# A change to a kernel

A Trainium2 kernel in Tile. Each change is traced through the code before it is run; then its result is given, and at the end why.

## The reference

~~~python
import numpy as np
def setup_inputs():
    m, k, n = 4096, 4096, 4096
    return {
        "a": np.random.randn(m, k).astype(np.float32),
        "b": np.random.randn(k, n).astype(np.float32),
        "bias": np.random.randn(n).astype(np.float32),
    }
def reference(a: np.ndarray, b: np.ndarray, bias: np.ndarray) -> np.ndarray:
    return np.tanh(np.matmul(a, b) + bias)
import numpy as _np_drawn
_drawn = setup_inputs
def setup_inputs():
    _np_drawn.random.seed(43460892)
    return _drawn()
~~~

## The kernel

This version passes the check below. Parts that the changes do not touch are left out, as marked.

~~~python
from contextlib import ExitStack
import concourse.bass as bass
import concourse.tile as tile
from concourse import mybir
from concourse._compat import with_exitstack
from concourse.bass import ds
P = 128
QP = 32
NB = 512
NCW = 2 * NB
T = 16
TB = 4
TP = T // 2
PLAIN = 3
WARM = 8
fp32 = mybir.dt.float32
fp16 = mybir.dt.float16
bf16 = mybir.dt.bfloat16
ADD = mybir.AluOpType.add
SUB = mybir.AluOpType.subtract
MUL = mybir.AluOpType.mult
TANH = mybir.ActivationFunctionType.Tanh
COPY = mybir.ActivationFunctionType.Copy
PRODUCTS = {
    0: ("m2", "s2", "b11"),
    2: ("m5", "s5", "b22"),
    4: ("m3", "a11", "d3"),
    5: ("m1", "s1", "d1"),
    6: ("m4", "a22", "d4"),
    8: ("m6", "s6", "e6"),
    10: ("m7", "s7", "e7"),
}
SLOTS = 7
LEAD = 3
FIRST = {0: 6, 2: 0, 4: 4, 5: 5, 6: 2, 8: 8, 10: 10}
LAST = (ds(0, 384), ds(384, 128))
TWICE = {1: ("m3", "m4"), 2: ("m3", "m4"), 3: ("m3", "m4")}
TWO = {"m3": ("a11", "d3", "c", 0), "m4": ("a22", "d4", "d", 1), "m6": ("s6", "e6", "w", None),
       "m2": ("s2", "b11", "z", None), "m5": ("s5", "b22", "d", None), "m7": ("s7", "e7", "d", None)}
STREAMED = (1,)
STREAM = ((1, 1), (0, 0), "d3", "d4", "d1", "e7", "e6")
FOUR = ((0, 0), "t1", (1, 0), "t2", "t3", (1, 1), "t4")
ADDED = {
    2: {("m2", "t3"): (-8, -4), ("m6", "t3"): (3, 6)},
    3: {("m2", "t3"): (-12, -10), ("m6", "t3"): (2, 5)},
}
STAGED = {2: (-6, -3, 0, 2, 5, 7), 3: (-8, -6, -4, 1, 4, 7)}
ASIDE = {2: (-9, -7, -5, -2, 4, 6), 3: (-12, -7, -10, -2, 6, 4)}
SAVED = {2: (-8, -5, -4, -2, -1, 1, 3, 5)}
SPARED = (1,)
S6_AT = 2
AWAY = {"m5": -14, "m7": -3}
FORMED = (10, 11, 12, 13), (15, 16, 17, 18)
AHEAD = (), ("a21", "a11")
KEPT_AT = {
    ("m5", "t1"): -7, ("m5", "t3"): -6, ("m5", "t2"): -1, ("m5", "t4"): 1,
    ("m7", "t1"): -4, ("m7", "t2"): 2, ("m7", "t3"): 3, ("m7", "t4"): 4,
}
FOURS = {2: 2, 3: 2}
CAST = {3: (-106, -103, -100, -97, -94, -91, -88, -85, -82, -79, -76, -73, -70, -67, -64, -61)}
BACK = {
    ("m4", "t3"): 5, ("m3", "t3"): 12, ("m7", "t3"): 1,
    ("b12", 0): 12, ("b12", 1): 12, ("b21", 0): 18, ("b21", 1): 18,
    ("b11", 0): 6, ("e6", 0): 2, ("e6", 1): 8, ("m5", "t3"): 12,
}
PLACE = {
    "m3": {"s2": 0, "s5": 1, "s1": 2, "s6": 3, "s7": 0},
    "m4": {"s2": 1, "s5": 2, "s1": 0, "s6": 3, "s7": 1},
    "m6": {"s2": 0, "s5": 2, "s1": 1, "s6": 3, "s7": 2},
}
OVER = {"e6": (0, 1), "e7": (1, 0)}
OVER_FOUR = {"t3": (0, 1)}
HALF = (ds(0, NB // 2), ds(NB // 2, NB // 2))
QUADS = ("a11", "a12", "a21", "a22")
SUMS = {
    "s2": ("a21", "a22", SUB), "s5": ("a12", "a11", SUB), "s1": ("a22", "a11", SUB),
    "s6": ("s2", "s1", ADD), "s7": ("s1", "s5", SUB),
}
ORDER = "ABCCBAABCCBAABCCBAABCCBA"
ROWS = {"A": (0, 1), "B": (2, 3), "C": (4, 5)}
CTILES = (("e7_2", "e6_2"), ("e7_3", "e6_3"))
# ... lines 82 to 89 left out
):
    nc = tc.nc
    M, K = a.shape
    K2, N = b.shape
    assert (M, K, K2, N) == (4096, 4096, 4096, 4096)
    NC = N // NCW
    NP = M // (2 * P)
    KQ = K // 4
    singles = ctx.enter_context(tc.tile_pool(name="singles", bufs=1))
    bops = ctx.enter_context(tc.tile_pool(name="bops", bufs=1))
    quads = ctx.enter_context(tc.tile_pool(name="quads", bufs=2))
    sums = ctx.enter_context(tc.tile_pool(name="sums", bufs=2))
    spare = ctx.enter_context(tc.tile_pool(name="spare", bufs=1))
    wide = ctx.enter_context(tc.tile_pool(name="wide", bufs=8))
    temps = ctx.enter_context(tc.tile_pool(name="temps", bufs=2))
    outs = ctx.enter_context(tc.tile_pool(name="outs", bufs=3))
    halves = ctx.enter_context(tc.tile_pool(name="halves", bufs=1))
    psum = ctx.enter_context(tc.tile_pool(name="psum", bufs=1, space=bass.MemoryType.PSUM))
    dram = ctx.enter_context(tc.tile_pool(name="dram", bufs=1, space=bass.MemoryType.DRAM))
    ctx.enter_context(tc.manual_schedule())
    def tt(out_, in0, in1, op):
        nc.vector.tensor_tensor(out=out_, in0=in0, in1=in1, op=op)
    zeros = singles.tile([P, NB // 2], fp16, name="zeros")
    idle = bops.tile([P, NB], fp16, name="idle", tag="d4_3")
    ident = singles.tile([P, P], fp16, name="ident")
    scratch = [dram.tile([P, 4, T, P], fp16, name=f"scratch_{i}") for i in range(NP)]
    def bank(n, s, what):
        two = items[n][2] is not None
        if what == "w":
            return banks[5 + 2 * (n % 2)]
        if what == "z":
            return banks[4 + 2 * (n % 2) + (s if two else 0)]
        return banks[(0 if what == "d" else 2) + (s if two else n % 2)]
    items = []
    for c in range(NC):
        order = list(range(NP)) if c % 2 == 0 else list(range(NP - 1, -1, -1))
        duo = tuple(order[:2])
        if c > 0:
            items += [(c, duo, 0, True), (c, duo, 1, True)]
        items += [(c, (i,), None, False) for i in order[2 if c else PLAIN:-2]]
        duo = tuple(reversed(order[-2:]))
# ... lines 131 to 157 left out
    def beginning(n):
        return begins.get(items[n][0], len(items))
    def by_two(n, what):
        return what in twos.get(n, ())
    def again(n):
        return items[n][3]
    def stays(n):
        return n + 2 < len(items) and items[n + 2][3]
    def natural(n):
        c, pairs, part, _ = items[n]
        return not again(n) and (c == 0 or (c == 1 and pairs[0] not in early))
    def kept(n):
        c, pairs, part, _ = items[n]
        return natural(n) and (c == 1 or pairs[0] in early)
    nat, aset = {}, {}
    def load_nat(n, r):
        c, pairs, part, _ = items[n]
        for u in range(2):
            if n < LEAD:
                tl = wide.tile([P, 4, KQ // 2], fp16, name="nat", tag="wide")
# ... lines 178 to 183 left out
            elif part is None:
                tl = wide.tile([P, 2, KQ], fp16, name="nat", tag="wide")
# ... lines 186 to 191 left out
            else:
                tl = wide.tile([P, 4, KQ // 2], fp16, name="nat", tag="wide")
# ... lines 194 to 200 left out
    def quad(n, name):
        if name not in aset[n]:
            pool, tag = (wide, "wide") if (n, name) in guests else (quads, name)
            aset[n][name] = pool.tile([P, T, P], fp16, name=name, tag=tag)
        return aset[n][name]
# ... lines 206 to 218 left out
    def turn(n, name, u):
        c, pairs, part, _ = items[n]
        r, h = int(name[1]) - 1, int(name[2]) - 1
        src = nat[n, r, u].rearrange("P mb (b h k) -> P mb b h k", h=2, k=TB * QP)[:, :, :, h, :]
        if part is None and n >= LEAD:
            dst = quad(n, name)[:, :, ds(u * 2 * QP, 2 * QP)]
        else:
            dst = quad(n, name)[:, ds(u * TP, TP), :]
        transpose(dst, src, h == 0 and not part and not (u and n < LEAD))
    def stored(n, name):
        c, pairs, part, _ = items[n]
        i = QUADS.index(name)
        if part is None:
            return [(quad(n, name), scratch[pairs[0]][:, i, :, :])]
        return [
            (quad(n, name)[:, ds(s * TP, TP), :], scratch[p][:, i, ds(part * TP, TP), :])
            for s, p in enumerate(pairs)
        ]
    def keep(n, name):
        if kept(n):
            for here, there in stored(n, name):
                nc.sync.dma_start(out=there, in_=here)
    def fetch(n, name):
        for here, there in stored(n, name):
            nc.sync.dma_start(out=here, in_=there)
    turns = [0]
    early_fetch = set()
    def new_sum(shape, dt, name, n=None):
        pool = sums
        if n is None or not (by_two(n, "m6") or by_two(n - 2, "m6") or n in fours or items[n][0] in FOURS and (not again(n) or items[n][2] in SPARED) and n < beginning(n)):
            turns[0] += 1
            pool = spare if turns[0] % 3 == 0 else sums
        return pool.tile(shape, dt, name=name, tag="sum")
    def by_four(x):
        return x if len(x.shape) == 4 else x.rearrange("p (a b) m -> p a b m", b=TB)
    def asum(n, name, half=None):
        s = aset[n]
        over = {"s2": "a21", "s5": "a12", "s6": "a21", "s7": "a12"}.get(name)
        if name == "s1" and n in fours:
            over = "a11"
# ... lines 259 to 275 left out
    side = bops.tile([P, TB, NCW], fp16, name="side", tag="side")
    def new_bop(name, blk):
        if blk == 0 and name in ("b11", "e6"):
            bop[name, blk] = side[:, :, ds(0 if name == "b11" else NB, NB)]
        else:
            bop[name, blk] = bops.tile([P, TB, NB], fp16, name=f"{name}_{blk}", tag=f"{name}_{blk}")
        return bop[name, blk]
    cast = {}
    def cast_b(c, blk, h, j):
        cast[c, blk, h, j] = dram.tile([P, TB, NB], fp16, name=f"cast_{c}_{blk}_{h}_{j}")
        load_b(cast[c, blk, h, j], c, blk, h, j)
    def load_b(dst, c, blk, h, j, nt=TB):
        there = cast.get((c, blk, h, j))
        if there is not None and there is not dst:
            nc.gpsimd.dma_start(out=dst, in_=there)
# ... lines 291 to 300 left out
    def load_raw(name, c, blk):
        raw[name, blk] = wide.tile([P, TB, NB], fp16, name=name, tag="wide")
        nt = TB // 2 if c == 2 and name == "b21" else TB
        load_b(raw[name, blk], c, blk, *((0, 1) if name == "b12" else (1, 0)), nt)
    def load_op(name, c, blk):
        load_b(new_bop(name, blk), c, blk, *((0, 0) if name == "b11" else (1, 1)))
    def bsum(name, blk):
        x, y, op = {
            "d3": ("b12", "b22", ADD), "d1": ("b11", "b22", SUB), "d4": ("b11", "b21", ADD),
            "e6": ("b11", "b12", ADD), "e7": ("b21", "b22", ADD),
        }[name]
        x, y = (bop[i, blk] if (i, blk) in bop else raw[i, blk] for i in (x, y))
        tt(new_bop(name, blk), x, y, op)
    bias_bc = singles.tile([P, NCW], fp32, name="bias_bc")
    def load_bias(c):
        nb = NB if c == NC - 1 else NCW
        for n0 in range(0, NCW, nb):
            src = bias[ds(c * NCW + n0, nb)]
            nc.sync.dma_start(
                out=bias_bc[:, ds(n0, nb)],
                in_=bass.AP(tensor=src.tensor, offset=src.offset, ap=[[0, P], *src.ap]),
            )
    def bias_parts():
        x = bops.tile([2 * QP, 2, NB], fp32, name="x", tag="d1_1")
        parts = bops.tile([2 * QP, 3, NB], bf16, name="parts", tag="d4_1")
        pick = bops.tile([2 * QP, 2, P], bf16, name="pick", tag="e6_1")
        nc.vector.memset(idle, 0.0)
        nc.vector.memset(ident, 1.0)
        nc.vector.memset(x[:, 0], 0.0)
        nc.sync.dma_start(out=x[::QP, 0], in_=bias[:NCW].rearrange("(j n) -> j n", n=NB))
        nc.vector.memset(pick, 0.0)
        for j in range(2):
            nc.vector.memset(pick[ds(j * QP, 1), j], 1.0)
        return x, parts, pick
    def split_bias(i, x, parts, pick):
        if i == 0:
            nc.vector.tensor_scalar(
                out=parts[:, 0], in0=x[:, 0], scalar1=3e38, scalar2=-3e38,
                op0=mybir.AluOpType.min, op1=mybir.AluOpType.max,
            )
            tt(x[:, 1], x[:, 0], parts[:, 0], SUB)
        else:
            nc.vector.tensor_copy(parts[:, 1], x[:, 1])
            tt(parts[:, 2], x[:, 1], parts[:, 1], SUB)
    def spread_bias(x, parts, pick):
        ps = [psum.tile([P, NB], fp32, name="spread", tag=f"ps_{4 + j}") for j in range(2)]
        for i in range(3):
            for j in range(2):
                nc.tensor.matmul(ps[j], pick[:, j], parts[:, i], start=i == 0, stop=i == 2)
        for j in range(2):
            nc.scalar.copy(bias_bc[:, ds(j * NB, NB)], ps[j])
    state, asides = {}, {}
    def last_product(n, left, right):
        c, (pair,), part, _ = items[n]
        st = state[n, 0]
        for to, half, queue in ((st["v"], LAST[0], nc.sync), (st["w"], LAST[1], nc.scalar)):
            for t in range(T):
                nc.tensor.matmul(
                    to[:, half], aset[n][left][:, t, :], bop[right, t // TB][:, t % TB, half],
                    start=False, stop=t == T - 1, skip_group_check=True,
                )
            o = new_out()
# ... lines 363 to 393 left out
    def store(o, pair, r, c, j):
        nc.sync.dma_start(
            out=out[ds((2 * pair + r) * P, P), ds(c * NCW + j * NB, NB)], in_=o
        )
    def new_out():
        return outs.tile([P, NB], fp32, name="o", tag="o")
    def result(src, *where):
        o = new_out()
        nc.scalar.activation(o, src, TANH)
        store(o, *where)
    def after(n, s, what, st):
# ... lines 405 to 407 left out
        if what == "m2":
# ... lines 409 to 411 left out
            if by_two(n, "m4") and n not in firsts:
                st["ds"] = temps.tile([P, NB], fp32, name="ds", tag="ds")
# ... lines 414 to 416 left out
            st["s"] = temps.tile([P, NB], fp32, name="s", tag="sc")
# ... lines 418 to 426 left out
        elif what == "m3":
            if last:
                st["cs"] = temps.tile([P, NB], fp32, name="cs", tag="sc")
# ... lines 430 to 433 left out
            else:
                asides[pair] = [
                    tl[:, i]
                    for tl in (wide.tile([P, 2, NB], fp32, name="aside", tag="wide") for _ in range(2))
# ... lines 438 to 454 left out
        elif what == "m4":
            if last:
                st["ds"] = temps.tile([P, NB], fp32, name="ds", tag="ds")
# ... lines 458 to 478 left out
    lefts, rights, away = [], {}, {}
    def new_right(what, *names):
        for name in names:
            rights[what, name] = wide.tile([P, TP, NB // 2], fp16, name="g", tag="wide")
    def new_lefts():
        lefts[:] = [
            tl[:, ds(i * TP, TP)]
            for tl in (wide.tile([P, T, P], fp16, name="h", tag="wide") for _ in range(2))
            for i in range(2)
        ]
    def quarter(what, r, j, i):
        return bop[TWO[what][1], 2 * r + i][:, :, HALF[j]]
    def part_of(form, i):
        return form[i] if isinstance(form, list) else form[:, ds(i * TB, TB)]
    def four_right(what, name, to, made=None):
        for i in range(2):
            here = part_of(to, i)
            of = part_of(made, i) if made is not None else None
            if name == "t1":
                tt(here, quarter(what, 0, 1, i), quarter(what, 0, 0, i), SUB)
            elif name == "t2":
                tt(here, of, quarter(what, 1, 1, i), ADD)
            elif name == "t3":
                tt(here, quarter(what, 0, 1, i), quarter(what, 1, 1, i), ADD)
            else:
                tt(here, quarter(what, 1, 0, i), of, SUB)
    def kept_form(what, name):
        if name == "t3":
            four_right(what, name, [quarter(what, 0, 1, i) for i in range(2)])
        else:
            four_right(what, name, rights[what, name], rights.get((what, {"t2": "t1", "t4": "t2"}.get(name))))
    def twice_right(what, name):
        x, y, op = {
            "d1": ((0, 0), (1, 1), SUB), "d4": ((0, 0), (1, 0), ADD), "d3": ((0, 1), (1, 1), ADD),
            "e6": ((0, 0), (0, 1), ADD), "e7": ((1, 0), (1, 1), ADD),
        }[name]
        over = OVER.get(name)
        for i in range(2):
            if (what, name) in rights:
                to = rights[what, name][:, ds(i * TB, TB)]
            else:
                to = quarter(what, *over, i)
            tt(to, quarter(what, *x, i), quarter(what, *y, i), op)
    def move(what, c, out_, *names):
        for name, (r, j) in (OVER_FOUR if c in FOURS else OVER).items():
            if names and name not in names:
                continue
            if out_:
                away[what, c, name] = dram.tile([P, TP, NB // 2], fp16, name=f"away_{what}_{c}_{name}")
            for i in range(2):
                there = away[what, c, name][:, ds(i * TB, TB)]
                here = quarter(what, r, j, i)
                nc.sync.dma_start(*(there, here) if out_ else (here, there))
    def twice_left(n, what, name):
        left = TWO[what][0]
        which = {
            "s2": ((1, 0), (1, 1)), "s5": ((0, 1), (0, 0)), "s1": ((1, 1), (0, 0)),
            "s6": ((1, 0), (0, 0)), "s7": ((0, 1), (1, 1)),
        }[name]
        x, y = (
            by_four(aset[(n, partner[n])[i]][left])[:, ds(h * TP // TB, TP // TB)] for i, h in which
        )
        tt(by_four(lefts[PLACE[what][name]]), x, y, SUB)
    def twice_clear(n, what):
        where = TWO[what][2]
        for i, j in ((n, 1), (partner[n], 0)):
            nc.scalar.copy(bank(i, 0, where)[:, HALF[j]], zeros)
    def twice(n, what, group):
# ... lines 547 to 549 left out
        def one(to, left, right):
            over = OVER.get(right, right)
            for t in range(TP):
                if isinstance(left, str):
                    at = lefts[PLACE[what][left]][:, t]
                else:
                    at = by_four(aset[left[0]][left_])[:, left[1] * TP // TB + t // TB, t % TB]
                if (what, right) in rights:
                    bt = rights[what, right][:, t]
                else:
                    bt = quarter(what, *over, t // TB)[:, t % TB]
                nc.tensor.matmul(
                    to, at, bt, start=False, stop=t == TP - 1, skip_group_check=True
                )
            if what == "m6":
# ... lines 565 to 571 left out
        if group == 0:
            x = halves.tile([P, NB // 2], fp32, name="x", tag="x")
# ... lines 574 to 578 left out
        elif group == 1:
# ... lines 580 to 583 left out
            x = halves.tile([P, NB // 2], fp32, name="x", tag="x")
# ... lines 585 to 589 left out
        if group in (2, 4):
            one(q[:, HALF[1]], "s6", "e6")
        if group in (2, 3) and what != "m6":
            twice_after(n, what)
# ... lines 594 to 603 left out
    def twice_after(n, what):
        c, (pair,), part, _ = items[n]
        st = state[n, 0]
        if what == "m3":
            st["cs"] = temps.tile([P, NB], fp32, name="cs", tag="sc")
# ... lines 609 to 619 left out
    def put_form(c, name):
        forms[c, name] = dram.tile([P, TP, NB // 2], fp16, name=f"form_{c}_{STREAM.index(name)}")
        for i in range(2):
            here = ds(i * TB, TB)
            if isinstance(name, tuple):
                nc.gpsimd.dma_start(out=forms[c, name][:, here], in_=quarter("m6", *name, i))
        if not isinstance(name, tuple):
            stage = rights["m6", name] = rights["m4", ("d1", "d4", "d3")[STREAM.index(name) % 3]]
            twice_right("m6", name)
            nc.gpsimd.dma_start(out=forms[c, name], in_=stage)
            del rights["m6", name]
    staged = {}
    def new_form(what, name):
        forms[what, name] = dram.tile(
            [P, TP, NB // 2], fp16, name=f"form_{what}_{(*FOUR, (0, 1)).index(name)}"
        )
    def put_four(what, name):
# ... lines 637 to 643 left out
        if name in ("t1", "t3"):
            staged.clear()
            staged[what, name] = spare.tile([P, TP, NB // 2], fp16, name="stage", tag="sum")
            four_right(what, name, staged[what, name])
        else:
            stage = staged.pop((what, {"t2": "t1", "t4": "t2"}[name]))
            staged[what, name] = stage
            four_right(what, name, stage, stage)
        nc.gpsimd.dma_start(out=forms[what, name], in_=staged[what, name])
    def put_sum(what, name, add):
        if not add:
            new_form(what, name)
        x, y = (0, 1), (1, 1)
        for i in range(2):
            nc.gpsimd.dma_start(
                out=forms[what, name][:, ds(i * TB, TB)], in_=quarter(what, *(y if add else x), i),
                accum_op=ADD if add else mybir.AluOpType.bypass,
            )
    def put_block(c, name, blk):
        blocks[c, name, blk] = dram.tile([P, TB, NB], fp16, name=f"block_{c}_{name}_{blk}")
        nc.gpsimd.dma_start(out=blocks[c, name, blk], in_=bop[name, blk])
    def begin(c):
        queue.extend((c, name) for n in streams[c] for name in STREAM)
        for i in range(4):
            pull()
    def pull():
        if queue:
            c, name = queue.pop(0)
            pulled[0] += 1
            i = pulled[0] % 4
            pool, tag = (bops, f"e6_{i}") if i else (spare, "sum")
            rights["m6", name] = pool.tile([P, TP, NB // 2], fp16, name="form", tag=tag)
            nc.gpsimd.dma_start(out=rights["m6", name], in_=forms[c, name])
    def bring_block(c, name, blk):
        if (c, name, blk) not in blocks:
            what = {"b11": "m2", "e6": "m6"}[name]
            r, i = divmod(blk, 2)
            to = new_bop(name, blk)
            for j in range(2):
                nc.gpsimd.dma_start(
                    out=to[:, :, HALF[j]], in_=forms[what, (r, j)][:, ds(i * TB, TB)]
                )
            return
        nc.gpsimd.dma_start(out=new_bop(name, blk), in_=blocks[c, name, blk])
    owner = {}
    free, held, placed, left_count, homes, returned = [], {}, {}, [0], {}, []
    def pull_four():
        if queue and free:
            what, name = queue.pop(0)
            tag = held[what, name] = free.pop(0)
            pool = spare if tag == "sum" else bops
            rights[what, name] = pool.tile([P, TP, NB // 2], fp16, name="form", tag=tag)
            nc.gpsimd.dma_start(out=rights[what, name], in_=forms[what, name])
    def let_go(what, name):
        tag = held.pop((what, name))
        if returned and not queue and tag != "sum":
            bring_block(returned[0], tag[:-2], int(tag[-1]))
        else:
            free.append(tag)
        pull_four()
    def half_of(n, what, h):
        return by_four(aset[n][TWO[what][0]])[:, ds(h * TP // TB, TP // TB)]
    def place_for(n, what, name):
        first = {"v3": "v1", "v4": "v2"}.get(name)
        if first and n in fours:
            k = next(i for i in range(4) if owner.get(i) == (what, first))
        else:
            k = left_count[0] % 4
            left_count[0] += 1
        owner[k] = what, name
        placed[what, name] = lefts[k]
        return lefts[k]
    def left(n, what, name):
        of = {"v2": "v1", "v4": "v2"}.get(name)
        if of:
            assert (what, of) in owner.values()
# ... lines 720 to 729 left out
    def pair_of(n, what):
        return [bank(i, 0, homes.get(what, TWO[what][2])) for i in (n, n + 1)]
    def between(n, what):
        if n not in fours:
            return bank(n, 0, "w")[:, HALF[TWO[what][3]]]
        i, where, half = {
            "m4": (n, "w", 0), "m3": (n + 1, "w", 0), "m2": (n, "w", 1), "m5": (n + 1, "w", 1),
            "m6": (n, "c", 0), "m7": (n + 1, "c", 0),
        }[what]
        return bank(i, 0, where)[:, HALF[half]]
    def multiply(n, what, to, left_, right):
        for t in range(TP):
# ... lines 742 to 744 left out
            else:
                at = half_of(n + left_[0], what, left_[1])[:, t // TB, t % TB]
            if (what, right) in rights:
                bt = part_of(rights[what, right], t // TB)[:, t % TB]
            else:
                bt = quarter(what, *OVER_FOUR.get(right, right), t // TB)[:, t % TB]
            nc.tensor.matmul(to, at, bt, start=False, stop=t == TP - 1, skip_group_check=True)
        if what in ("m2", "m6"):
            let_go(what, right)
    def third(src, spread=False):
        if spread:
            x = new_out()[:, ds(0, NB // 2)]
        else:
            x = halves.tile([P, NB // 2], fp32, name="x", tag="x")
        nc.scalar.copy(x, src)
        return x
    def group0(n, what):
        p, q = pair_of(n, what)
        multiply(n, what, p[:, HALF[0]], (0, 0), (0, 0))
        nc.scalar.copy(p[:, HALF[1]], p[:, HALF[0]])
        multiply(n, what, between(n, what), "v1", "t1")
    def group1(n, what, spread=False):
        p, q = pair_of(n, what)
        multiply(n, what, p[:, HALF[0]], (0, 1), (1, 0))
        multiply(n, what, p[:, HALF[1]], "v2", "t2")
        nc.scalar.copy(q[:, HALF[0]], p[:, HALF[1]])
        x = third(between(n, what), spread)
        return (
            lambda: tt(p[:, HALF[1]], p[:, HALF[1]], x, ADD),
            lambda: tt(q[:, HALF[1]], q[:, HALF[0]], x, ADD),
        )
    def single(n, what, *numbers):
        p, q = pair_of(n, what)
        for i in numbers:
            if i == 3:
                multiply(n, what, p[:, HALF[1]], "v4", (1, 1))
            else:
                multiply(n, what, q[:, HALF[0]], *(("v3", "t3") if i == 7 else ((1, 1), "t4")))
    adds = {}
    def twice_four(n, what, group):
# ... lines 785 to 789 left out
        elif group == 2:
            single(n, what, 7, 3)
            adds[what][1]()
            twice_after(n, what)
        else:
            single(n, what, 4)
            if what == "m4":
                twice_after(n + 1, what)
    def four_clear(n, what):
        seed(n, TWO[what][2], 0)
        seed(n, "w", TWO[what][3])
    def whole(n, left_, right, parts=None, anew=False, steps=range(T)):
        at = by_four(aset[n][left_])
        for to, half in parts or ((bank(n, 0, "z"), ds(0, NB)),):
            for t in steps:
                nc.tensor.matmul(
                    to[:, half], at[:, t // TB, t % TB], bop[right, t // TB][:, t % TB, half],
                    start=anew and t == 0, stop=t == T - 1, skip_group_check=True,
                )
    def resident(what, name):
        if what == "m7" and name in ("t1", "t2"):
            j = ("t1", "t2").index(name)
            rights[what, name] = [side[:, :, ds(j * NB + i * NB // 2, NB // 2)] for i in range(2)]
        elif name != "t3":
            pool, tag = (bops, "e6_1") if (what, name) == ("m5", "t2") else (
                (sums if what == "m5" else spare), "sum"
            )
            rights[what, name] = pool.tile([P, TP, NB // 2], fp16, name="form", tag=tag)
        kept_form(what, name)
    def resident_at(k):
        for form, at in KEPT_AT.items():
            if at == k:
                resident(*form)
    def seed(n, where, half):
        nc.scalar.copy(bank(n, 0, where)[:, HALF[half]], zeros)
    def give_back(c, step):
        for (name, part), at in BACK.items():
            if at == step:
                if name in ("m3", "m4", "m5", "m7"):
                    move(name, c, False, part)
                elif name in ("b12", "b21"):
                    load_raw(name, c + 1, part)
                else:
                    bring_block(c, name, part)
    left_over = []
    def more():
        while left_over:
            left_over.pop(0)()
    def four(n):
        c = items[n][0]
        p, q, m = n, n + 1, n + 2
        first, last = n == begins[c], m == len(items)
        leave = m not in fours and not last
        homes.update({"m5": "d", "m6": "w", "m7": "d"})
        pair = {i: items[i][1][0] for i in (p, q)}
        st = {i: state.setdefault((i, 0), {}) for i in (p, q)}
        def forms_at(k):
            if first:
                resident_at(k)
        def step(k):
            if leave:
                give_back(c, k)
        def one_whole(what, i, steps=range(T)):
            _, left_, right = next(v for v in PRODUCTS.values() if v[0] == what)
            at = "w" if what == "m6" else "z"
            whole(i, left_, right, ((bank(i, 0, at), ds(0, NB)),), what == "m6", steps)
        def store_half(o, i, r, j, queue):
            queue.dma_start(
                out=out[ds((2 * pair[i] + r) * P, P), ds(c * NCW + r * NB + HALF[j].start, HALF[j].size)],
                in_=o[:, HALF[j]],
            )
        def end(name, i, r, j):
            nc.scalar.activation(st[i][name], st[i][name], TANH)
            store(st[i][name], pair[i], r, c, j)
        def take_d(i):
            st[i]["ds"] = temps.tile([P, NB], fp32, name="ds", tag="ds")
            tt(st[i]["ds"], bank(i, 0, "d"), bias_bc[:, :NB], ADD)
        def take_c(i):
            st[i]["s"] = temps.tile([P, NB], fp32, name="s", tag="sc")
            tt(st[i]["s"], bank(i, 0, "c"), bias_bc[:, NB:], ADD)
        def take_m2(i):
            tt(st[i]["ds"], st[i]["ds"], bank(i, 0, "z"), ADD)
            result(st[i]["ds"], pair[i], 1, c, 0)
        def take_m5(i):
            st[i]["o"] = new_out()
            tt(st[i]["o"], st[i]["s"], bank(i, 0, "d"), ADD)
            end("o", i, 0, 1)
        def less_m5(i):
            tt(st[i]["ds"], st[i]["ds"], bank(i, 0, "d"), SUB)
        def take_m1(i):
            tt(st[i]["s"], st[i]["s"], bank(i, 0, "z"), SUB)
        def take_m6(i, anew=False):
            tt(st[i]["s"], st[i]["s"], bank(i, 0, "w"), ADD)
            if anew:
                seed(i, "w", 0)
            end("s", i, 1, 1)
        def take_m7(i, anew=False):
            tt(st[i]["ds"], st[i]["ds"], bank(i, 0, "z" if leave else "d"), SUB)
            if anew:
                seed(i, "d", 0)
            end("ds", i, 0, 0)
        def less_m1(i):
            tt(st[i]["ds"], st[i]["ds"], bank(i, 0, "z"), SUB)
        step(0)
        group0(n, "m4")
        more()
        left(n, "m4", "v2")
        group0(n, "m3")
        left(n, "m3", "v2")
        left(n, "m4", "v3")
        step(1)
        w, w2 = group1(n, "m4")
        left(n, "m3", "v3")
        left(n, "m4", "v4")
        forms_at(0)
        u, u2 = group1(n, "m3", True)
        step(2)
        single(n, "m4", 7)
        w2()
        left(n, "m3", "v4")
        single(n, "m3", 7)
        u2()
        forms_at(1)
        seed(p, "z", 0)
        seed(p, "w", 1)
        seed(q, "w", 1)
        single(n, "m4", 3)
        w()
        single(n, "m4", 4)
        step(5)
        for i in (p, q):
# ... lines 921 to 924 left out
        seed(p, "d", 0)
        single(n, "m3", 3)
        u()
        take_d(q)
        left(n, "m5", "v1")
        group0(n, "m2")
        left(n, "m2", "v2")
        take_c(p)
        single(n, "m3", 4)
        step(6)
        left(n, "m5", "v2")
        take_c(q)
        seed(p, "c", 0)
        group0(n, "m5")
        step(7)
        left(n, "m2", "v3")
        w, w2 = group1(n, "m2")
        left(n, "m5", "v3")
        left(n, "m2", "v4")
        forms_at(2)
        asum(p, "s1")
        if not last:
            fetch(m, "a22")
        u, u2 = group1(n, "m5", True)
        step(8)
        single(n, "m2", 7)
        w2()
        left(n, "m5", "v4")
        single(n, "m5", 7)
        u2()
        asum(p, "s6")
        seed(p, "w", 0)
        single(n, "m2", 3)
        w()
        single(n, "m2", 4)
        step(9)
        take_m2(p)
        asum(q, "s1")
        single(n, "m5", 3)
        if not last:
            fetch(m + 1, "a22")
        take_m2(q)
        asum(q, "s6")
        if not leave:
            left(n, "m6", "v1")
        u()
        take_m5(p)
        less_m5(p)
        seed(p, "d", 0)
        seed(q, "c", 0)
        asum(p, "s7")
        single(n, "m5", 4)
        step(10)
        one_whole("m1", p)
        take_m5(q)
        if leave:
            less_m5(q)
            asum(q, "s7")
            take_m1(p)
            if not last:
                fetch(m, "a11")
            for name in ("t1", "t2", "t4"):
                del rights["m5", name], rights["m7", name]
            step(11)
            one_whole("m1", q)
            take_m1(q)
            step(12)
            for i in (p, q):
                one_whole("m6", i)
                step(14 if i == p else 16)
                take_m6(i)
                one_whole("m7", i)
                if i == p:
                    fetch(m, "a21")
                    fetch(m, "a12")
                    asum(m, "s2")
                take_m7(i)
                step(15 if i == p else 17)
                if i == p:
# ... lines 1004 to 1011 left out
        asum(q, "s7")
        left(n, "m7", "v1")
        left(n, "m6", "v2")
        group0(n, "m6")
        less_m5(q)
        take_m1(p)
        if not last:
            fetch(m, "a11")
        left(n, "m7", "v2")
        one_whole("m1", q)
        left(n, "m6", "v3")
        less_m1(p)
        group0(n, "m7")
        left(n, "m7", "v3")
        w, w2 = group1(n, "m6")
        take_m1(q)
        if not last:
# ... lines 1029 to 1031 left out
        forms_at(3)
        u, u2 = group1(n, "m7", True)
        if not last:
            fetch(m, "a12")
        less_m1(q)
        left(n, "m7", "v4")
        if last:
            parts = {"m6": ("s", "w", ADD, 1.0, 1), "m7": ("ds", "d", SUB, -1.0, 0)}
            def first_half(what):
                name, at, op, scale, r = parts[what]
                o, here = st[q][name], bank(q, 0, at)
                tt(here[:, HALF[0]], here[:, HALF[0]], o[:, HALF[0]], op)
                tt(o[:, HALF[1]], o[:, HALF[1]], here[:, HALF[1]], op)
                nc.scalar.activation(o[:, HALF[1]], o[:, HALF[1]], TANH)
                store_half(o, q, r, 1, nc.sync)
            single(n, "m6", 3)
            w()
            take_m6(p)
            single(n, "m7", 3)
            u()
            take_m7(p)
            single(n, "m6", 7)
            w2()
            first_half("m6")
            single(n, "m7", 7)
            u2()
            first_half("m7")
            for what in ("m6", "m7"):
                name, at, op, scale, r = parts[what]
                single(n, what, 4)
                o = st[q][name]
                nc.scalar.activation(o[:, HALF[0]], bank(q, 0, at)[:, HALF[0]], TANH, scale=scale)
                store_half(o, q, r, 0, nc.sync if what == "m6" else nc.scalar)
            return
        single(n, "m6", 7)
        w2()
        single(n, "m7", 7)
        u2()
        forms_at(4)
        single(n, "m6", 3)
        w()
        take_m6(p, True)
        single(n, "m7", 3)
        u()
        take_m7(p, True)
        single(n, "m7", 4)
        fetch(m + 1, "a12")
        seed(p, "c", 0)
        left(m, "m4", "v1")
        single(n, "m6", 4)
        fetch(m + 1, "a21")
        take_m7(q)
        left(m, "m3", "v1")
        def close():
            take_m6(q, True)
        left_over.append(close)
    def take_d(n):
        st = state[n, 0]
        st["ds"] = temps.tile([P, NB], fp32, name="ds", tag="ds")
        nc.scalar.copy(st["ds"], st["d"])
    STAGES = [(w, f) for w in ("m2", "m6") for f in ("t1", "t2", "t4", "t3")]
    def begin_four(c):
        s0 = SLOTS * (begins[c] - 2)
        n = next(n for n in firsts if firsts[n] == c)
        at_slot(SLOTS * n + 4, take_d, n)
        added = ADDED.get(c, {})
        for stage, slots in added.items():
            for add, at in enumerate(slots):
                at_slot(s0 + at, put_sum, *stage, add)
        for at, stage in zip(
            STAGED[c] + ASIDE[c],
            [i for i in STAGES if i not in added] + [(w, f) for w in ("m2", "m6") for f in ((0, 0), (1, 0), (1, 1))],
        ):
            at_slot(s0 + at, put_four, *stage)
        saved = (*(("b11", blk) for blk in range(4)), *(("e6", blk) for blk in range(4)))
        for at, (name, blk) in zip(SAVED.get(c, ()), saved):
            at_slot(s0 + at, put_block, c, name, blk)
    def turn_over(c):
        m = begins[c]
        p, q = m - 2, m - 1
        left_count[0] = 0
        del free[:]
        def slot(at):
            for f, args in work.pop(SLOTS * p + at, ()):
                if f in (put_four, put_sum, put_block):
                    f(*args)
# ... lines 1118 to 1131 left out
        product(p, *PRODUCTS[8])
        single(p, "m4", 7)
        adds["m4"][1]()
        product(q, *PRODUCTS[2])
        resident_at(-7)
        single(p, "m4", 3)
        twice_after(p, "m4")
        twice_four(p, "m4", 3)
# ... lines 1140 to 1170 left out
    def lead_bias(n):
        nc.scalar.copy(bank(n, 0, "d"), bias_bc[:, :NB])
    def set_aside(st):
        st["zs"] = temps.tile([P, NB], fp32, name="zs", tag="sc")
        nc.scalar.copy(st["zs"], st["z"])
    def lead_add(n):
        c, (pair,), part, _ = items[n]
        st = state[n, 0]
        if n == 0:
            set_aside(st)
        tt(st["d"], st["d"], st["zs"], ADD)
        st["ds"] = temps.tile([P, NB], fp32, name="ds", tag="ds")
        nc.scalar.copy(st["ds"], st["d"])
    def lead_after(n, what, st):
# ... lines 1185 to 1190 left out
        elif what == "m3":
            st["cs"] = temps.tile([P, NB], fp32, name="cs", tag="sc")
            nc.scalar.copy(st["cs"], st["c"])
            result(st["d"], pair, 1, c, 0)
        elif what == "m1":
            st["v"] = st["c"]
            tt(st["v"], st["cs"], st["w"], SUB)
        elif what == "m5":
            o = new_out()
            tt(o, st["cs"], st["z"], ADD)
# ... lines 1201 to 1203 left out
        elif what == "m6":
            result(st["v"], pair, 1, c, 1)
        elif what == "m7":
            o = new_out()
            tt(o, st["ds"], st["w"], SUB)
# ... lines 1209 to 1211 left out
    def at_slot(slot, f, *args):
        work.setdefault(slot, []).append((f, args))
    def prepare(n):
# ... lines 1215 to 1218 left out
        elif natural(n):
            loads = {0: (-5, -4), 1: (4, 5), 2: (6, 7)}.get(n, (s0 - 7, s0 - 4))
            for r in (1, 0):
                at_slot(loads[1 - r], load_nat, n, r)
                if n == 1 and r:
                    at_slot(loads[0], store_ends, "A")
            turns = {
# ... lines 1226 to 1228 left out
                3: (("a22", (15, 15)), ("a21", (17, 17)), ("a11", (18, 18)), ("a12", (19, 19))),
            }.get(n, [(i, (s0 + x, s0 + y)) for i, (x, y) in {
                "a22": (0, 0), "a21": (2, 2), "a11": (3, 4), "a12": (5, 5)
            }.items()])
# ... lines 1233 to 1274 left out
        for name, at in sums_at.items():
# ... lines 1276 to 1282 left out
    def change(c, part, n):
        s0 = SLOTS * n
        blks = (2 * part, 2 * part + 1)
        for i, blk in enumerate(blks):
            at_slot(s0 + 1, load_op, "b11", c, blk)
            at_slot(s0 + 3, load_op, "b22", c, blk)
            at_slot(s0 + (4 if part else -3), load_raw, "b12", c, blk)
            at_slot(s0 + (8 if part else -2), load_raw, "b21", c, blk)
            s1 = s0 + 2 * part + i
            at_slot(s1 + 8, bsum, "d3", blk)
            at_slot(s1 + 9, bsum, "e6", blk)
            at_slot(s1 + 11, bsum, "d1", blk)
            at_slot(s1 + 12, bsum, "d4", blk)
            at_slot(s1 + 13, bsum, "e7", blk)
    mb = {}
    def opening_b(i, *js):
        for j in js or (0, 1):
            name = f"b{i % 2 + 1}{j + 1}"
            if i % 2 == j:
                load_op(name, 0, i // 2)
            else:
                load_raw(name, 0, i // 2)
    def right(kt, j):
        i, t = divmod(kt, TB)
        name = f"b{i % 2 + 1}{j + 1}"
        return (bop if i % 2 == j else raw)[name, i // 2][:, t, :]
    def down(m, j, k0, k1, fresh=False, stop=False):
        for kt in range(k0, k1):
            nc.tensor.matmul(
                mb[m % 4, j], aq[m, kt // T][:, kt % T, :], right(kt, j),
                start=fresh and kt == k0, stop=stop and kt == k1 - 1, skip_group_check=True,
            )
    aq = {}
    for h in range(2):
        for m in range(4):
            aq[m, h] = quads.tile([P, T, P], fp16, name=f"o{QUADS[m]}", tag=QUADS[m])
        for m in ROWS["C"]:
            aq[m, h] = bops.tile([P, T, P], fp16, name="ao", tag=CTILES[h][m - 4])
    rest = [(temps, "sc"), (temps, "ds"), (outs, "o"), (temps, "sc"), (temps, "ds"), (outs, "o"), (outs, "o")]
    taken = [0]
    def narrow(name):
        pool, tag = rest[taken[0] % len(rest)]
        taken[0] += 1
        return pool.tile([P, NB], fp32, name=name, tag=tag)
    spill = {}
    def put_aside(m, j):
        spill[m, j] = narrow("spill")
        nc.scalar.copy(spill[m, j], mb[m % 4, j])
    def bring_back(m, j):
        nc.scalar.copy(mb[m % 4, j], spill.pop((m, j)))
    def add_bias(m, aside):
        for j in range(2):
            to = spill[m, j] if aside else mb[m, j]
            tt(to, to, bias_bc[:, ds(j * NB, NB)], ADD)
    landed = {}
    def land(key, m, k0, nk, nrow=2):
        tl = new_sum([P, 4 * nrow, nk * QP], fp16, "land")
        for q in (0, 2, 1, 3):
            src = a[ds(m * P, nrow * P), ds(q * KQ + k0 * QP, nk * QP)]
            nc.gpsimd.dma_start(
                out=tl[ds(q * QP, QP)], in_=src.rearrange("(mb p) k -> p mb k", p=QP)
            )
        landed[key] = (tl, m, k0, nk)
    def turn_in(key, rows, k0=None, nk=None):
        tl, m0, l0, ln = landed[key]
        k0, nk = (l0, ln) if k0 is None else (k0, nk)
        for m in rows:
            src = tl[:, ds(4 * (m - m0), 4), ds((k0 - l0) * QP, nk * QP)]
            transpose(
                aq[m, k0 // T][:, ds(k0 % T, nk), :],
                src.rearrange("P mb (b k) -> P mb b k", k=min(nk, TB) * QP), k0 == 0,
            )
    def fill(n, w):
        ps = psum.tile([P, NB], fp32, name="warm", tag="ps_3")
        for i in range(n):
            nc.tensor.matmul(
                ps[:, ds(0, w)], idle[:, :P], idle[:, :w], start=i == 0, stop=i == n - 1
            )
    first = new_sum([P, 4, 4, TB * QP], fp16, "first")
    coarse = [bops.tile([P, 4, TB * QP], fp32, name="coarse", tag=t) for t in ("d3_1", "d3_2")]
    def load_first(m, queue, out_):
        src = a[ds(m * P, P), :].rearrange("p (q k) -> p q k", q=4)[:, :, ds(0, TB * QP)]
        queue.dma_start(out=out_, in_=src)
# ... lines 1366 to 1374 left out
    load_first(3, nc.gpsimd, first[:, 3])
    new_bop("b11", 0)
    raw["b12", 0] = side[:, :, ds(NB, NB)]
    for t in range(0, TB, 2):
# ... lines 1379 to 1387 left out
    def turn_first(m, copy):
        if m < 2:
            copy(first[:, m], coarse[m])
        if m == 0:
            split_bias(0, *bias_tiles)
        tp = psum.tile([P, TB, P], fp16, name="tp", tag=f"ps_{4 + m}")
        for t in range(TB):
            nc.tensor.transpose(tp[:, t, :], first[:, m, :].rearrange("P q (x t) -> P t (q x)", t=TB)[:, t], ident)
        for t in range(0, TB, 2):
            copy(aq[m, 0][:, ds(t, 2), :], tp[:, ds(t, 2), :])
# ... lines 1398 to 1409 left out
    for m in range(4):
        for j in range(2):
            mb[m, j] = psum.tile([P, NB], fp32, name=f"ps_{2 * m + j}", tag=f"ps_{2 * m + j}")
    banks = [mb[i] for i in ((3, 0), (0, 0), (2, 1), (1, 0), (2, 0), (0, 1), (3, 1), (1, 1))]
    ends = {}
    def end(m, j):
        if m in ROWS["C"]:
            if m not in ends:
                ends[m] = wide.tile([P, 2, NB], fp32, name="ends", tag="wide")
            o = ends[m][:, j]
        else:
            ends[m, j] = o = narrow("o") if m in ROWS["B"] or (m, j) == (0, 1) else new_out()
        nc.scalar.activation(o, mb[m % 4, j], TANH)
    def store_ends(g):
        for j in range(2):
            for m in reversed(ROWS[g]):
                nc.gpsimd.dma_start(
                    out=out[ds(m * P, P), ds(j * NB, NB)],
                    in_=ends[m][:, j] if g == "C" else ends[m, j],
                )
# ... lines 1430 to 1460 left out
    def last_visit(j):
        for m in ROWS["A"]:
            down(m, j, 7 * TB, 8 * TB, stop=True)
            end(m, j)
# ... lines 1465 to 1551 left out
    for c, slots in CAST.items():
        s0 = SLOTS * next(n for n in range(len(items)) if items[n][0] == c - 1)
        which = [(blk, h, j) for h, j in ((0, 1), (1, 0), (0, 0), (1, 1)) for blk in range(4)]
        for at, where in zip(slots, which):
# ... lines 1556 to 1569 left out
        for name, at in (("s2", 1), ("s5", 1), ("s1", 2), ("s6", 3), ("s7", 4)):
# ... lines 1571 to 1597 left out
    for slot in range(1 - len(ORDER), SLOTS * len(items)):
        if slot in handed:
# ... lines 1600 to 1621 left out
_INS = ['a', 'b', 'bias']
_OUTS = [((4096, 4096), 'float32')]
def kernel(**inputs):
# ... lines 1625 to 1631 left out
    for name in _INS:
# ... lines 1633 to 1636 left out
        args.append(nc.dram_tensor(f"in_{name}_dram", a.shape, _mybir.dt.from_np(a.dtype), kind="ExternalInput").ap())
    for i, (shape, dtype) in enumerate(_OUTS):
        dt = _mybir.dt.from_np(_np.dtype(dtype))
        args.append(nc.dram_tensor(f"out_{i}_dram", shape, dt, kind="ExternalOutput").ap())
# ... lines 1641 to 1646 left out
~~~

## The check

Each version is built for the chip and then run in the instruction-level simulator with its race detector on. The run must end, and the outputs must be finite and agree with the reference within bounds. A version can fail by a data race, a semaphore race, a deadlock, NaN or inf, wrong values, a read of memory that it has not written, or a refusal by the build. The simulator fills memory that was never written with NaN and refuses most reads of bytes that still belong to an earlier tile. Tile gives a tile its slot at its first write; tiles of one tag take their slots in the order in which the code first writes them, while other ready work may be reordered; a deadlock over slots is found when the kernel is built.

## Change 1, to the kernel above

~~~diff
--- before.py
+++ after.py
@@ -53,15 +53,15 @@
 FORMED = (10, 11, 12, 13), (15, 16, 17, 18)
 AHEAD = (), ("a21", "a11")
 KEPT_AT = {
-    ("m5", "t1"): -7, ("m5", "t3"): -6, ("m5", "t2"): -1, ("m5", "t4"): 1,
-    ("m7", "t1"): -4, ("m7", "t2"): 2, ("m7", "t3"): 3, ("m7", "t4"): 4,
+    ("m5", "t1"): -7, ("m5", "t3"): -6, ("m5", "t2"): -3, ("m5", "t4"): -2,
+    ("m7", "t1"): -4, ("m7", "t2"): 0, ("m7", "t3"): 2, ("m7", "t4"): 1,
 }
 FOURS = {2: 2, 3: 2}
 CAST = {3: (-106, -103, -100, -97, -94, -91, -88, -85, -82, -79, -76, -73, -70, -67, -64, -61)}
 BACK = {
     ("m4", "t3"): 5, ("m3", "t3"): 12, ("m7", "t3"): 1,
     ("b12", 0): 12, ("b12", 1): 12, ("b21", 0): 18, ("b21", 1): 18,
-    ("b11", 0): 6, ("e6", 0): 2, ("e6", 1): 8, ("m5", "t3"): 12,
+    ("b11", 0): 6, ("e6", 0): 2, ("e6", 1): 3, ("m5", "t3"): 12,
 }
 PLACE = {
     "m3": {"s2": 0, "s5": 1, "s1": 2, "s6": 3, "s7": 0},
@@ -811,9 +811,9 @@
             j = ("t1", "t2").index(name)
             rights[what, name] = [side[:, :, ds(j * NB + i * NB // 2, NB // 2)] for i in range(2)]
         elif name != "t3":
-            pool, tag = (bops, "e6_1") if (what, name) == ("m5", "t2") else (
-                (sums if what == "m5" else spare), "sum"
-            )
+            pool, tag = {
+                ("m7", "t4"): (bops, "e6_1"), ("m5", "t4"): (spare, "sum"),
+            }.get((what, name), (sums, "sum"))
             rights[what, name] = pool.tile([P, TP, NB // 2], fp16, name="form", tag=tag)
         kept_form(what, name)
     def resident_at(k):
@@ -890,6 +890,9 @@
             end("ds", i, 0, 0)
         def less_m1(i):
             tt(st[i]["ds"], st[i]["ds"], bank(i, 0, "z"), SUB)
+        if leave:
+            for name in ("t1", "t2", "t4"):
+                del rights["m7", name]
         step(0)
         group0(n, "m4")
         more()
@@ -984,7 +987,7 @@
             if not last:
                 fetch(m, "a11")
             for name in ("t1", "t2", "t4"):
-                del rights["m5", name], rights["m7", name]
+                del rights["m5", name]
             step(11)
             one_whole("m1", q)
             take_m1(q)
@@ -1044,18 +1047,18 @@
                 tt(o[:, HALF[1]], o[:, HALF[1]], here[:, HALF[1]], op)
                 nc.scalar.activation(o[:, HALF[1]], o[:, HALF[1]], TANH)
                 store_half(o, q, r, 1, nc.sync)
+            single(n, "m6", 7)
+            w2()
+            first_half("m6")
+            single(n, "m7", 7)
+            u2()
+            first_half("m7")
             single(n, "m6", 3)
             w()
             take_m6(p)
             single(n, "m7", 3)
             u()
             take_m7(p)
-            single(n, "m6", 7)
-            w2()
-            first_half("m6")
-            single(n, "m7", 7)
-            u2()
-            first_half("m7")
             for what in ("m6", "m7"):
                 name, at, op, scale, r = parts[what]
                 single(n, what, 4)
@@ -1068,12 +1071,12 @@
         single(n, "m7", 7)
         u2()
         forms_at(4)
+        single(n, "m7", 3)
+        u()
+        take_m7(p, True)
         single(n, "m6", 3)
         w()
         take_m6(p, True)
-        single(n, "m7", 3)
-        u()
-        take_m7(p, True)
         single(n, "m7", 4)
         fetch(m + 1, "a12")
         seed(p, "c", 0)
~~~

### Trace

1. The hunks in order.
 - `KEPT_AT`: m5 t2 moves -1 to -3, m5 t4 1 to -2, m7 t2 2 to 0, m7 t3 3 to 2, m7 t4 4 to 1.
 - `BACK`: `("e6", 1)` moves from step 8 to step 3.
 - `resident`: m5 t2 goes from `bops` tag `e6_1` to `sums`; m5 t4 from `sums` to `spare`; m7 t4 from `spare` to `bops` tag `e6_1`. Shape stays `[P, TP, NB // 2]` fp16.
 - `four`: `del rights["m7", name]` moves from after step 10 to the start of a leaving four; m5's deletion stays.
 - Last four: number 7 of m6 and m7, with `w2`, `u2`, `first_half`, moves ahead of number 3.
 - Ordinary four: m7's number 3 and `take_m7(p, True)` move ahead of m6's.

2. Do the new form times keep their inputs? The m5 order is t1 (-7), t3 (-6), t2 (-3), t4 (-2). t3 overwrites quarter (0,1). t2 is `tt(here, of, quarter(what, 1, 1, i), ADD)` with `of` from t1, and t4 is quarter (1,0) minus t2. Neither reads (0,1), so t3 in front of them is harmless. The m7 order is t1 (-4), t2 (0), t4 (1), t3 (2). t4 needs t2, and t3 needs an untouched (0,1), which only t3 overwrites. The copy out of m7's quarter is placed at -3 by `AWAY`, ahead of t3.

3. Is each m7 form made before its use? In the first four, `forms_at(0)` follows `group1(n, "m4")`, `forms_at(1)` follows `u2()` of m3, and `forms_at(2)` stands in front of `group1(n, "m5", True)`. m7's first multiply is `group0(n, "m7")`, later than all of these. Closed by that order.

4. m7 t2 lies in `side[:, :, 512:1024]`, the bytes of e6 block 0. Earlier whole m6 products read that block. Such products belong to `turn_over`, as in `product(p, *PRODUCTS[8])`, whose remainder is left out. Offset 0 is still inside `four`. No printed line puts a whole m6 between offsets 0 and 2 there.

5. Does the early `del rights["m7", name]` remove something still read, or something not yet made? In a leaving four m7 is done by `one_whole("m7", i)`, which reads `bop`, not `rights`. The `return` path of that branch is partly left out, but no printed m7 `multiply` lies on it. If one four were both `first` and `leave`, t2 would not exist yet and the deletion would raise KeyError. The old kernel, which passes, formed m7 t4 at 4, behind the `return` of the leaving branch, and deleted it inside that branch, so the leaving four is a later one than the first. No KeyError follows.

6. The last four. `group1` has already copied U2 with `nc.scalar.copy(q[:, HALF[0]], p[:, HALF[1]])`, so number 3, which goes on accumulating into `p[:, HALF[1]]`, cannot leak into q. `w2` sets q's second half from q's first half plus x, and needs number 7 only. `first_half` folds `o` into `here[:, HALF[0]]` before number 4 adds on top, as before. m6's forms now go t3, then (1,1), which is the order in `FOUR`. Arithmetic holds.

7. The ordinary four. m7 number 3, `u`, `take_m7(p, True)` write bank d of p; m6 number 3, `w`, `take_m6(p, True)` write bank w of p. The two chains share no PSUM bank, and `x` differs: m6's is in `halves`, m7's in an `outs` tile through `spread`. The exchange is neutral.

8. Slots: `sums` has two, now m5 t1 and t2, where m5 t1 and t4 were. `spare` has one, now held by m5 t4 from -2. Whether `free` holds the tag `"sum"` is set in the left-out part of `turn_over`, so a clash with `pull_four` is undecided and is not relied on.

9. Tag `e6_1`. It has one slot (`bops`, `bufs=1`). In the first four m7 t4 takes it with `forms_at(1)`, displacing `bop["e6", 1]`. The leaving four reads e6 whole:
 `for i in (p, q): one_whole("m6", i)`, which runs `bop[right, t // TB]` for t = 0..15, so block 1 at t = 4..7. Who puts block 1 back? `give_back` does, under `if at == step`, an exact match. The entry now says 3.

10. Which step numbers are called? The printed calls are 0, 1, 2, 5, 6, 7, 8, 9, 10, 11, 12, then `step(14 if i == p else 16)` and `step(15 if i == p else 17)`. From `step(2)` to `step(5)` every line is printed: `single(n, "m4", 7)`, `w2()`, the m3 work, three `seed` calls, `single(n, "m4", 3)`, `w()`, `single(n, "m4", 4)`. No `step(3)` is among them. Every old entry of `BACK` names a printed step, apart from 18, which can only be in the left-out tail (1004 to 1011).

11. Could a left-out line call it? Lines 921 to 924 lie after `step(5)`. m2's v1 and p's `take_d` are needed before the printed `group0(n, "m2")` and `take_d(q)` but are not printed, and the loop over (p, q) would suit the sums s2 and s5; the four lines have other work. A step 3 behind step 5 would be odd, though it cannot be excluded from the text.

12. Could `let_go` bring it instead? It calls `bring_block(returned[0], tag[:-2], int(tag[-1]))` only for tags in `held`, taken from `free`. `e6_1` is held through the first four by m7 t4, as it was earlier by m5 t2, which is why `BACK` has its own entry. No printed line puts `e6_1` in `free`.

13. Consequence. `bop["e6", 1]` still names the tile from before the fours. Its accessors then include m6 in the leaving four. m7 t4's write in the first four needs the slot, and the slot is released only after all accessors of the older tile. The matmul `single(n, "m7", 4)` of the first four waits for t4, and TensorE issues the later `one_whole("m6", i)` behind it. So t4 waits for m6, and m6 waits for t4: a cycle over a slot, found at build. Were the slot handed over anyway, the read would meet another tile's bytes.

14. Weighing. The reorderings of steps 6 and 7 and the earlier forms close. The entry `("e6", 1): 3` names a step with no printed call, which leaves e6 block 1 displaced when the leaving four reads it. That fault does not depend on the schedule; its only escape is a hidden call in four left-out lines. The forecast is a deadlock over the slot of `e6_1`; a read of another tile's data ranks second.

Verdict before the run: it deadlocks (chance of passing: 17 in 100).

### Result

The version deadlocked.

~~~text
DeadlockException: Deadlock detected!
Tile a22_7692 (needed by I-7693, InstDMACopy from kernel.py::243) is waiting for a slot of tag 'a22' (without tag= or offset=, a tile's tag is its name) of pool 'quads' (bufs=2); all of that tag's slots are held by a22_7362, a22_7364.
Tile form_7571 (needed by I-7572, InstTensorTensor from kernel.py::111) is waiting for a slot of tag 'e6_1' of pool 'bops' (bufs=1); all of that tag's slots are held by e6_1_6440.
Tile form_7629 (needed by I-7630, InstDMACopy from kernel.py::696) is waiting for a slot of tag 'b11_2' of pool 'bops' (bufs=1); all of that tag's slots are held by form_7276.
If the tiles on a line above must be live at the same time, raise bufs= for their tag or give some of them another tag.
  line 1644, in kernel: with _tile.TileContext(nc) as tc:
~~~

## Trying a fix

Steps 10 and 13 found it. form_7571 is m7 t4; e6_1_6440 is the old block 1, unreleased because `("e6", 1): 3` meets no call. The a22 and b11_2 lines are likely waits behind it. Step 5 is called and still precedes 8.

~~~diff
--- before.py
+++ after.py
@@ -62,5 +62,5 @@
     ("m4", "t3"): 5, ("m3", "t3"): 12, ("m7", "t3"): 1,
     ("b12", 0): 12, ("b12", 1): 12, ("b21", 0): 18, ("b21", 1): 18,
-    ("b11", 0): 6, ("e6", 0): 2, ("e6", 1): 3, ("m5", "t3"): 12,
+    ("b11", 0): 6, ("e6", 0): 2, ("e6", 1): 5, ("m5", "t3"): 12,
 }
 PLACE = {
~~~

`step(5)` now makes a new tile for e6 block 1 before both whole m6 products, so the old tile no longer waits for them. The slot's m7 t4 was last read by number 4 of m7 in an earlier four, so the copy cannot close a cycle. No tag or slot is added. The remaining risk is a second fault around the spare slot, where m5 t4 now sits from -2; the message shows no wait for tag "sum", which makes that less likely. Chance of passing: 86 in 100.

The patched version passed the check.

The run confirms that an entry at a called step ends the deadlock, and no wait over the spare slot appeared. It did not test the pool changes or the reordered products one by one, and the patched version was not run on a chip. The patch cures the fault and gives up only the number 3: block 1 still comes back earlier than the old step 8. The reading of the `a22` and `b11_2` lines as waits behind it stays likely.

## Why change 1 failed

The deciding rule comes from the code: `give_back` acts only under `if at == step`, so an entry of `BACK` counts only if `four` calls its number. The slot wait comes from the message. The kernel before the change shared `e6_1` with a form in the same way, and `("e6", 1): 8` with the printed `step(8)` protected it.

On a chip. The build stops while the instructions are being ordered, so no program exists and nothing reaches a chip.

The trace in hindsight. The forecast of a deadlock was right. Steps 9, 10 and 13 decided it, and they hold. Steps 8, 11 and 12 leaned on left-out lines. The result settles step 11's escape: no unseen call brought block 1 back in time. The patched version keeps the new pools for m5 t4 and m7 t4 and the reordered products, so step 8's doubt over `spare` did no harm there. The second outcome in step 14, a read of another tile's data, was not met.

To carry over. When a table entry fires only on an exact step number, as in `if at == step`, check any changed number against the list of calls: an entry that never fires can leave a single-slot tile waiting behind its own replacement.
